# A change to a kernel

A Trainium2 kernel in raw Bass. Each change is traced through the code before it is run; then its result is given, and at the end why.

## The inputs

From the reference program:

~~~python
D_MODEL = 1024
BATCH = 1
SEQ = 256
DEPTH = 1
SSM_EXPAND = 2
SSM_D_INNER = SSM_EXPAND * D_MODEL
SSM_HEAD_DIM = 64
SSM_HEADS = SSM_D_INNER // SSM_HEAD_DIM
SSM_GROUPS = 4
SSM_STATE = 128
SSM_CONV = 4
SSM_CHUNK = 128
SSM_CONV_DIM = SSM_D_INNER + 2 * SSM_GROUPS * SSM_STATE
ATT_HEADS = 16
ATT_HEAD_DIM = 64
ATT_WIDTH = ATT_HEADS * ATT_HEAD_DIM
IDX_HEADS = 8
IDX_HEAD_DIM = 64
TOPK_MAX = 256
Q_BLOCK = 128
NEG_INF = -1e30
MEM_LEN = 256
X_HEADS = 4
X_HEAD_DIM = D_MODEL // X_HEADS
MOE_GROUPS = 4
MOE_EXPERTS_PER_GROUP = 8
MOE_EXPERTS = MOE_GROUPS * MOE_EXPERTS_PER_GROUP
MOE_TOPK = 2
MOE_HIDDEN = 512
EPS = 1e-6
IN_SPLIT_SIZES = (SSM_D_INNER, SSM_CONV_DIM, SSM_HEADS,
                  ATT_WIDTH, ATT_HEAD_DIM, ATT_HEAD_DIM,
                  IDX_HEADS * IDX_HEAD_DIM, IDX_HEAD_DIM, IDX_HEADS,
                  D_MODEL, D_MODEL)
D_IN_PROJ = sum(IN_SPLIT_SIZES)
kernel_name = "hybrid_ssd_dsa_hmoe_block"
~~~

The reference program's inputs, by name, type and shape:

~~~text
x: float32 [1, 256, 1024]
mem: float32 [1, 256, 1024]
norm_mix: float32 [1, 1024]
w_in: float32 [1, 1024, 8936]
conv_w: float32 [1, 3072, 4]
conv_b: float32 [1, 3072]
dt_bias: float32 [1, 32]
a_log: float32 [1, 32]
d_skip: float32 [1, 32]
ssm_norm: float32 [1, 2048]
w_ssm_out: float32 [1, 2048, 1024]
w_att_out: float32 [1, 1024, 1024]
w_mix_out: float32 [1, 1024, 1024]
norm_x: float32 [1, 1024]
norm_mem: float32 [1, 1024]
w_xq: float32 [1, 1024, 1024]
w_xkv: float32 [1, 1024, 2048]
w_xo: float32 [1, 1024, 1024]
norm_moe: float32 [1, 1024]
w_rg: float32 [1, 1024, 4]
b_rg: float32 [1, 4]
w_re: float32 [1, 1024, 32]
b_re: float32 [1, 32]
w_e_gate: float32 [1, 32, 1024, 512]
w_e_up: float32 [1, 32, 1024, 512]
w_e_down: float32 [1, 32, 512, 1024]
norm_final: float32 [1024]
~~~

## The kernel

This version passes the check below. Parts that the changes do not touch are left out, as marked.

~~~python
import concourse.bass as bass
from concourse import mybir
from contextlib import ExitStack
F32 = mybir.dt.float32
F32R = mybir.dt.float32r
I32 = mybir.dt.int32
ACT = mybir.ActivationFunctionType
ALU = mybir.AluOpType
AXX = mybir.AxisListType.X
P = 128
SEQ, D = 256, 1024
NT = SEQ // P
# ... lines 13 to 17 left out
X_HEADS = 4
EXPERTS, GROUPS, PER_GROUP, HID = 32, 4, 8, 512
CAP = 64
PAIRS = EXPERTS // 2
MAX_PASSES = SEQ // CAP
# ... lines 23 to 25 left out
RING = 5
# ... lines 27 to 34 left out
def hybrid_block(nc, x, mem, norm_mix, w_in, conv_w, conv_b, dt_bias, a_log, d_skip, ssm_norm,
# ... lines 36 to 38 left out
    with ctx:
# ... lines 40 to 44 left out
        KB = 1024
# ... lines 46 to 65 left out
        a_hi = place("a_hi", [P, 8, SEQ], "bc", F32R)
        qT = place("qT", [P, 8, SEQ], "q")
        a_lo = place("a_lo", [P, 8, SEQ], "q", F32R)
        xres = place("xres", [P, NT, D], "x")
# ... lines 70 to 90 left out
        comb_all = place("comb_all", [P, NT, MAX_PASSES * EXPERTS], "misc", skip=16 * KB)
# ... lines 92 to 100 left out
        st = sb("st", [P, 480])
# ... lines 102 to 109 left out
        vx = memn
# ... lines 111 to 123 left out
        pXT = flat_work[:, 2048:3072].rearrange("p (n w) -> p n w", n=2)
# ... lines 125 to 154 left out
        S = place("S", [P, NT, 4, CAP], "work", F32R)
# ... lines 156 to 159 left out
        bank = [ctx.enter_context(nc.psum_tensor(f"bank{i}", [P, 512], F32)) for i in range(8)]
# ... lines 161 to 178 left out
        ms_ready = sem("ms_ready")
        rstd_done = sem("rstd_done")
        xn_ready = sem("xn_ready")
# ... lines 182 to 202 left out
        r_ready, seg_ready, dec_ready, m_ready, y_ready, y_used = (
            sem(n) for n in ("r_ready", "seg_ready", "dec_ready", "m_ready", "y_ready", "y_used"))
        yg_ready, sq_ready, ssq_mm, ssq_rows = (sem(n) for n in ("yg_ready", "sq_ready", "ssq_mm", "ssq_rows"))
        y_hi_done, y_lo_done = sem("y_hi_done"), sem("y_lo_done")
        pv_lo, mix_ready, mix_hi, mix_lo, xo_lo = (
            sem(n) for n in ("pv_lo", "mix_ready", "mix_hi", "mix_lo", "xo_lo"))
        gn_ms, gn_rstd = sem("gn_ms"), sem("gn_rstd")
        xs_ready, xmx_ready, xexp_done, xpn_ready, xpt_ready, xpt_evac, xo_ready, xo_evac = (
            sem(n) for n in ("xs_ready", "xmx_ready", "xexp_done", "xpn_ready", "xpt_ready", "xpt_evac",
                             "xo_ready", "xo_evac"))
        rl_ready, rexp_in, rexp_done, rmask, rpos = (
            sem(n) for n in ("rl_ready", "rexp_in", "rexp_done", "rmask", "rpos"))
        counts_read, comb_ready = sem("counts_read"), sem("comb_ready")
        route_ready = sem("route_ready")
        m_sel, m_gath, m_xg, m_silu, m_h, m_tr, m_ht, m_ts, m_st, m_yhi, m_ylo, m_sc = (
            sem("moe_" + n) for n in ("selected", "gathered", "xg", "silu", "h", "transposed", "hT", "slots_turned", "slots_out",
                                      "y_hi", "y_lo", "scattered"))
        xn_hi_done, xn_lo_done = sem("xn_hi_done"), sem("xn_lo_done")
        group_used, down_left = sem("group_used"), sem("down_left")
        residual_in = sem("residual_in")
# ... lines 223 to 228 stand in the diff
            g = 6 * pair + off
            if g == 1:
                return MOE_RING, 16
            return turn_of(g) % MOE_RING, 16 * (turn_of(g) // MOE_RING + 1)
        def loop_place(j, o, off):
            g = turn_of(LOOPED) + 6 * o + off
# ... lines 235 to 237 left out
            return s, 16 * (past + each.index(6 * o + off) + 1) + 16 * len(each) * j
        steps = (["k", "ki", "tm"] + [f"qi{b}" for b in range(4)] + [f"bc{b}" for b in range(8)]
# ... lines 240 to 242 left out
                 + [f"vx{c}{i}" for c in range(2) for i in range(NT)] + [f"qx{b}" for b in range(8)]
                 + [f"xo{c}{i}" for c in range(2) for i in range(NT)])
        STEP = {s: n for n, s in enumerate(steps)}
        by_dve = [s[:2] in ("ao", "so", "mo", "xo") for s in steps]
# ... lines 247 to 250 left out
        def wait_evac(eng, name_or_n):
            n = STEP[name_or_n] if isinstance(name_or_n, str) else name_or_n
            if by_dve[n]:
                eng.wait_ge(evac_dve, sum(by_dve[:n + 1]))
            elif by_conv[n]:
                eng.wait_ge(conv_done, n - CONV_0 + 1)
            else:
                eng.wait_ge(evac_act, sum(by_act[:n + 1]))
# ... lines 259 to 306 left out
        def _(sp):
# ... lines 308 to 332 left out
            for i in range(NT):
                sp.dma_start(xres[:, i, :], x[0, P * i:P * i + P, :]).then_inc(x_in, 16)
            sp.dma_start(g_mix, norm_mix[0, :].rearrange("(p t) -> p t", t=KT)).then_inc(gmix_in, 16)
            for n, (name, src, k) in enumerate(units):
                if n >= RING:
                    wait_used(sp, n - RING)
                dst = raw_w[:, n % RING, 0:unit_len(n)].rearrange("p (t n) -> p t n", t=k)
                if n < len(PIECES):
                    for d0, s0, w in PIECES[n]:
                        sp.dma_start(dst[:, :, d0:d0 + w], cols(w_in, s0, w)).then_inc(landed[n], 16)
                else:
                    sp.dma_start(dst, src).then_inc(landed[n % RING], 16)
                if n == 2:
                    for dst, src in small_dmas:
                        sp.dma_start(dst, src).then_inc(prm_in, 16)
                if name == "ao3":
                    sp.wait_ge(y_ready, 16)
                    for i in range(NT):
                        sp.dma_start(memx[:, i, :], mem[0, P * i:P * i + P, :]).then_inc(mem_in, 16)
                if name == "so4":
                    sp.wait_ge(proj_ready, STEP["g15"] + 1)
                    for i in range(NT):
                        sp.dma_start(xres[:, i, :], x[0, P * i:P * i + P, :]).then_inc(x_in, 16)
# ... lines 356 to 358 left out
                if name == "vx00":
                    sp.wait_ge(mix_ready, 8)
                    first_load(2, 0)
                    first_load(2, 1)
                if name == "xo00":
                    first_load(3, 0)
            def over_ring(g, a, raw_slot=None, hi_slot=None):
# ... lines 366 to 372 stand in the diff
            over_ring(5, 1, hi_slot=2)
            over_ring(6, 0, raw_slot=0)
            over_ring(6, 1, raw_slot=1)
            over_ring(7, 0, raw_slot=2)
# ... lines 377 to 381 left out
            sp.wait_ge(rl_ready, 2)
            first_load(9, 0)
            sp.wait_ge(residual_in, 1)
            sp.wait_ge(xn_lo_done, NT)
            first_load(8, 1)
            for g in range(MOE_RING + 1, MOE_GROUPS):
                sp.wait_ge(group_used, 1 if g == MOE_RING + 1 else g - MOE_RING + 1)
                for a in range(2):
                    load_part(turn_of(g) % MOE_RING, a, 2 * (g // 6) + a, *load_of(g % 6), by_columns=g >= MOE_GROUPS - 2)
            sp.wait_ge(route_ready, 1)
            n_pass = sp.value_load(n_it[0:1, 1:2], min_val=1, max_val=MAX_PASSES)
            with sp.If(n_pass > 1):
                with sp.Fori(1, n_pass) as r:
                    with sp.Fori(0, PAIRS // 2) as j:
                        for m in range(12):
                            used = m - 9 if m >= 9 else m + 9 - 12 if m < 3 else m - 12
                            sp.wait_ge(group_used, MOE_GROUPS * r + 12 * j + used + 1)
                            for a in range(2):
                                load_part((turn_of(LOOPED) + m) % MOE_RING, a, 4 * j + 2 * (m // 6) + a, *load_of(m % 6),
                                          by_columns=m >= 10)
            for i in range(NT):
                sp.wait_ge(f_out, i + 1)
                sp.dma_start(out[0, P * i:P * i + P, :], outb[:, i, :]).then_inc(stored, 16)
            sp.wait_ge(stored, 16 * NT)
        @block.gpsimd
        def _(pool):
            chain = [0]
            def link(ins):
                chain[0] += 1
                ins.then_inc(pool_chain, 1)
                pool.wait_ge(pool_chain, chain[0])
# ... lines 413 to 415 left out
            nc.gpsimd.memset(st[:, 470:474], 0.0).then_inc(ident_ready, 1)
# ... lines 417 to 423 left out
            nc.gpsimd.memset(st[:, 475:476], 0.0).then_inc(consts, 1)
# ... lines 425 to 461 left out
            def gate_y(b):
                pool.wait_ge(y_used, b + 1)
# ... lines 464 to 482 left out
        def _(act):
            chain = [0]
            def link(ins):
                chain[0] += 1
                ins.then_inc(act_chain, 1)
                act.wait_ge(act_chain, chain[0])
# ... lines 489 to 500 left out
            def transposed_hi(dst):
                for i in range(NT):
                    for q in range(2):
                        g = group[0]
                        act.wait_ge(tr_gain, g + 1)
                        nc.scalar.activation(dst[:, 4 * q:4 * q + 4, P * i:P * i + P],
                                             tr_tmp[:, g % 2, :].rearrange("p (k t) -> p k t", k=4), ACT.Copy)\
                            .then_inc(tr_hi, 1)
                        group[0] += 1
            def norm_stats(n, src, junk_to, between=None):
                for i in range(NT):
                    last = nc.scalar.activation(junk_to[:, i, :], src[:, i, :], ACT.Square,
                                                accum_out=st[:, 4 * n + i:4 * n + i + 1])
                last.then_inc(ssq_done, 1)
                if between is not None:
                    split_hi_through(between)
                act.wait_ge(ms_ready, n + 1)
                nc.scalar.activation(st[:, 4 * n + 2:4 * n + 4], st[:, 4 * n + 2:4 * n + 4], ACT.Sqrt)\
                    .then_inc(rstd_done, 1)
            def warm_sqrt():
                nc.scalar.activation(st[:, 474:475], st[:, 470:471], ACT.Sqrt)
            def norm_stats_by_tile(prefix, n, junk_to):
                warm_sqrt()
                for c in range(2):
                    for i in range(NT):
                        wait_evac(act, f"{prefix}{c}{i}")
                        k = 140 + 4 * (n - 2) + 2 * i + c
                        last = nc.scalar.activation(junk_to[:, i, 512 * c:512 * c + 512],
                                                    xres[:, i, 512 * c:512 * c + 512], ACT.Square,
                                                    accum_out=st[:, k:k + 1])
# ... lines 531 to 540 stand in the diff
                    split_hi_through(UN[FIRST_STEP[name]] + 2)
                act.wait_ge(proj_ready, n + 1)
                src = bank[bank_no[n]][:, 0:SEQ] if src is None else src
                nc.scalar.activation(dst, src, ACT.Copy, scale=scale).then_inc(evac_act, 1)
# ... lines 545 to 547 left out
            norm_stats(0, xres, xn0)
# ... lines 549 to 557 left out
            nc.scalar.activation(st[:, 160:224], st[:, 160:224], ACT.Exp).then_inc(dt_exp, 1)
# ... lines 559 to 570 left out
            def conv_out(n):
                act.wait_ge(conv_done, n + 1)
                dst = bc[:, n, :] if n < 8 else ysT[:, n - 8, :]
                nc.scalar.activation(dst, cacc[:, n % 4, :], ACT.Silu).then_inc(conv_silu, 1)
# ... lines 575 to 584 left out
            for n, name in enumerate(xbc):
# ... lines 586 to 588 left out
                if n == 14:
                    act.wait_ge(acs_ready, 1)
                    nc.scalar.activation(acs_rows[:, :], bank[6][:, 128:384], ACT.Copy).then_inc(acs_hi, 1)
# ... lines 592 to 606 left out
            def values_hi(b):
                act.wait_ge(pv_ready, b + 1)
                nc.scalar.activation(a_hi[:, b, :], bank[6 + b % 2][:, 0:SEQ], ACT.Copy).then_inc(pv_evac, 1)
# ... lines 610 to 664 left out
            norm_stats(1, memx, memn, between=UN["ao2"] + 2)
            act.wait_ge(gn_ms, 1)
            nc.scalar.activation(rs_bc, rs_bc, ACT.Sqrt).then_inc(gn_rstd, 1)
            split_hi_through(UN["ao3"] + 2)
            transposed_hi(u_hi)
            for b in range(8):
                split_hi_through(UN[f"so{b}"] + 2)
                if b >= 1:
                    act.wait_ge(mix_ready, b)
                    nc.scalar.activation(a_hi[:, b - 1, :], mix_tmp[:, (b - 1) % 2, :], ACT.Copy).then_inc(mix_hi, 1)
            act.wait_ge(mix_ready, 8)
            nc.scalar.activation(a_hi[:, 7, :], mix_tmp[:, 1, :], ACT.Copy).then_inc(mix_hi, 1)
# ... lines 677 to 680 left out
            def mem_values(c):
                for i in range(NT):
                    n = STEP[f"vx{c}{i}"]
                    evac(f"vx{c}{i}", vx[:, i, 512 * c:512 * c + 512], src=bank[n % 2][:, :])
            mem_values(0)
            transposed_hi(a_hi)
# ... lines 687 to 692 stand in the diff
                    act.wait_ge(xmx_ready, n + 1)
                    if h >= 2:
                        act.wait_ge(xpt_ready, h - 1)
                    nc.scalar.activation(pX[:, 2 * (h % 2) + i, 0:256], bank[4 + i][:, 0:256], ACT.Exp,
# ... lines 697 to 710 stand in the diff
                act.wait_ge(rstd_done, 5 + i)
                nc.scalar.activation(xn_hi[:, i, :, :], xres[:, i, :].rearrange("p (c k) -> p k c", k=KT), ACT.Copy,
                                     scale=st[:, 14 + i:15 + i]).then_inc(xn_hi_done, 1)
            act.wait_ge(rexp_in, 1)
            nc.scalar.activation(rt[:, 80:88], rt[:, 80:88], ACT.Exp).then_inc(rexp_done, 1)
            act.wait_ge(rexp_in, 2)
            nc.scalar.activation(rt[:, 256:320], rt[:, 256:320], ACT.Exp).then_inc(rexp_done, 1)
            act.wait_ge(xpt_ready, X_HEADS)
            act.dma_start(gain_f, norm_final.rearrange("(o d) -> o d", o=1).to_broadcast([P, D]))\
                .then_inc(gainf_in, 16)
            def silu_and_y_hi(used, by_columns, left):
                act.wait_ge(group_used, used + 2)
                nc.scalar.activation(hs, bank[4][:, :], ACT.Silu).then_inc(m_silu, 1)
                for c in range(2):
                    if c == 1 or by_columns:
# ... lines 726 to 728 left out
                    nc.scalar.activation(y_pair_hi[:, c, :], bank[2 + c][:, :], ACT.Copy).then_inc(m_yhi, 1)
            for n in range(PAIRS - 2):
                silu_and_y_hi(6 * n, False, n + 1)
            act.wait_ge(route_ready, 1)
            n_more = act.value_load(n_it[0:1, 2:3], min_val=1, max_val=PAIRS // 2 * (MAX_PASSES - 1) + 1)
# ... lines 734 to 744 left out
            for i in range(NT):
                act.wait_ge(f_ms, i + 1)
                nc.scalar.activation(st[:, 136 + i:137 + i], st[:, 136 + i:137 + i], ACT.Sqrt).then_inc(f_rstd, 1)
        @block.vector
        def _(dve):
            chain = [0]
            def link(ins):
                chain[0] += 1
                ins.then_inc(dve_chain, 1)
                dve.wait_ge(dve_chain, chain[0])
            tt, ts_, stt = nc.vector.tensor_tensor, nc.vector.tensor_scalar, nc.vector.scalar_tensor_tensor
            group, split, split_groups = [0], [0], [0]
            def split_lo_through(n):
                while split[0] <= min(n, len(units) - 1):
# ... lines 759 to 762 left out
                    tt(lo_w[:, m % RING, 0:w], raw_w[:, m % RING, 0:w], hi_w[:, m % HI_RING, 0:w].bitcast(F32),
                       ALU.subtract).then_inc(lo_done, 1)
# ... lines 765 to 768 left out
            def norm_rows(n, src, dst):
# ... lines 770 to 772 left out
                nc.vector.reciprocal(st[:, c + 2:c + 4], st[:, c + 2:c + 4]).then_inc(ms_ready, 1)
                dve.wait_ge(rstd_done, n + 1)
                for i in range(NT):
                    ts_(dst[:, i, :], src[:, i, :], st[:, c + 2 + i:c + 3 + i], None, ALU.mult).then_inc(xn_ready, 1)
            def columns_of(i, gain, hiT, loT, tiles=1):
                def low(i, q, g):
                    dve.wait_ge(tr_hi, g + 1)
                    blk = (slice(None), slice(4 * q, 4 * q + 4), slice(P * i, P * i + P))
                    tt(loT[blk], tr_tmp[:, g % 2, :].rearrange("p (k t) -> p k t", k=4), hiT[blk].bitcast(F32),
                       ALU.subtract).then_inc(tr_evac, 1)
# ... lines 783 to 798 left out
            def rows_turned(c, i):
                g = group[0]
                dve.wait_ge(tr_ready, g + 1)
                nc.vector.tensor_copy(tT[:, 4 * c:4 * c + 4, P * i:P * i + P],
                                      bank[2 + g % 2][:, :].rearrange("p (k t) -> p k t", k=4)).then_inc(tr_evac, 1)
                group[0] += 1
# ... lines 805 to 826 left out
            stt(e1, dt, -2.0, r, ALU.mult, ALU.add).then_inc(dt_exp_in, 1)
# ... lines 828 to 845 left out
            for b in range(4):
# ... lines 847 to 858 left out
                nc.vector.tensor_copy(st[:, 472:473], st[:, 473:474]).then_inc(idx_used, 1)
# ... lines 860 to 868 left out
            def cb_out(g):
# ... lines 870 to 873 left out
                tt(cbm[:, g, 256:384], ps[:, 256:384], tri[:, :], ALU.mult).then_inc(cb_done, 1)
            def decay_biases():
# ... lines 876 to 880 left out
                tt(bias3[:, 1, :], bias3[:, 1, :], bias3[:, 0, :], ALU.add).then_inc(acs_done, 1)
# ... lines 882 to 902 left out
            for j in range(4):
# ... lines 904 to 907 left out
                if j == 1:
                    link(ts_(selm[:, :], isc[:, :], TAKEN, -1.0, ALU.is_equal, ALU.add))
                    stt(selm[:, :], selm[:, :], -NEG, caus[:, :], ALU.mult, ALU.add).then_inc(mask_ready, 1)
# ... lines 911 to 916 left out
            def softmax_in(b):
                dve.wait_ge(sc_ready, b + 1)
                c = 72 + 4 * (b % 2)
                for a in range(2):
# ... lines 921 to 924 left out
                    tt(pb, bank[4 + a][:, 0:384], albi[:, a, :], ALU.add).then_inc(sc_used, 1)
                dve.wait_ge(sc_used, 2 * b + 2)
                for a in range(2):
# ... lines 928 to 930 left out
                    last = nc.vector.tensor_reduce(out=st[:, c + 2 * a + 1:c + 2 * a + 2], in_=pb[:, 128:384],
                                                   axis=AXX, op=ALU.max, negate=True)
                last.then_inc(mx_ready, 1)
            def sums(b):
                c = 80 + 4 * (b % 2)
                dve.wait_ge(exp_done, b + 1)
                nc.vector.reciprocal(st[:, c + 16:c + 20], st[:, c:c + 4]).then_inc(rcp_ready, 1)
# ... lines 938 to 956 left out
            def y_out(b):
                dve.wait_ge(y_ready, b + 1)
                stt(ysT[:, b, :], ysT[:, b, :], dskip[:, b:b + 1], bank[6 + b % 2][:, 0:SEQ], ALU.mult, ALU.add)\
                    .then_inc(y_used, 1)
# ... lines 961 to 996 left out
            def att_gate(b):
# ... lines 998 to 1001 left out
                tt(gates[:, 8 + b, :], bank[n % 2][:, 0:SEQ], gates[:, 8 + b, :], ALU.mult).then_inc(evac_dve, 1)
            for b in range(8):
                att_gate(b)
                if b == 1:
                    dve.wait_ge(ssq_mm, 4)
                    nc.vector.tensor_copy(rs_bc, bank[2][:, 0:SEQ]).then_inc(ssq_rows, 1)
                if b == 2:
                    dve.wait_ge(ssq_mm, 5)
                    link(ts_(rs_bc, bank[2][:, SEQ:2 * SEQ], 1.0 / (32 * D_INNER), EPS, ALU.mult, ALU.add))
                    nc.vector.reciprocal(rs_bc, rs_bc).then_inc(gn_ms, 1)
# ... lines 1012 to 1019 left out
            for b in range(8):
                n = STEP[f"so{b}"]
                split_lo_through(UN[f"so{b}"] + 2)
                link(tt(gates[:, b, :], gates[:, b, :], rs_bc, ALU.mult))
# ... lines 1024 to 1029 left out
                tt(m, bank[n % 2][:, 0:SEQ], gates[:, b, :], ALU.mult).then_inc(evac_dve, 1)
                wait_evac(dve, n)
                tt(m, m, gates[:, 8 + b, :], ALU.add).then_inc(mix_ready, 1)
                dve.wait_ge(mix_hi, b + 1)
                tt(a_lo[:, b, :], m, a_hi[:, b, :].bitcast(F32), ALU.subtract).then_inc(mix_lo, 1)
            def residual_add(prefix, c, i):
                n = STEP[f"{prefix}{c}{i}"]
                dve.wait_ge(proj_ready, n + 1)
                d = xres[:, i, 512 * c:512 * c + 512]
                tt(d, bank[n % 2][:, :], d, ALU.add).then_inc(evac_dve, 1)
                split_lo_through(UN[f"{prefix}00"] + 3 + 2 * c + i)
            def inverse_mean_of_rows(nn, i):
                dve.wait_ge(ssq_done, 2 * nn - 1 + i)
                r, k = st[:, 4 * nn + 2 + i:4 * nn + 3 + i], 140 + 4 * (nn - 2) + 2 * i
                inverse_mean(r, st[:, k:k + 1], st[:, k + 1:k + 2]).then_inc(ms_ready, 1)
                return r
            def residual_and_norm(prefix, nn, dst):
                split_lo_through(UN[f"{prefix}00"] + 2)
# ... lines 1048 to 1058 stand in the diff
            residual_and_norm("mo", 2, xn1)
            split_lo_through(UN["vx10"])
            columns_of(0, g_x, a_hi, a_lo, NT)
            split_lo_through(UN["qx0"])
# ... lines 1063 to 1073 stand in the diff
                    dve.wait_ge(xs_ready, n + 1)
                    nc.vector.tensor_reduce(out=st[:, 104 + n:105 + n], in_=bank[4 + i][:, 0:256], axis=AXX,
                                            op=ALU.max, negate=True).then_inc(xmx_ready, 1)
                for i in range(NT):
                    n = NT * h + i
                    dve.wait_ge(xexp_done, n + 1)
                    link(nc.vector.reciprocal(st[:, 120 + n:121 + n], st[:, 112 + n:113 + n]))
                    pb = pX[:, 2 * (h % 2) + i, 0:256]
# ... lines 1082 to 1088 stand in the diff
                    cross_lo(h - 1)
            cross_lo(X_HEADS - 1)
            split_lo_through(UN["xo00"] + 2)
            residual_add("xo", 0, 0)
            residual_add("xo", 0, 1)
            for i in range(NT):
                rows_turned(0, i)
            residual_add("xo", 1, 0)
            inverse_mean_of_rows(3, 0)
            residual_add("xo", 1, 1)
            for i in range(NT):
                rows_turned(1, i)
            inverse_mean_of_rows(3, 1)
            iota_b = iota64[:, :].unsqueeze(1).to_broadcast([P, 4, CAP])
            def select(turn):
                for i in range(NT):
                    pc = pos_all[:, i, bass.ds(4 * turn, 4)].unsqueeze(2).to_broadcast([P, 4, CAP])
                    last = tt(S[:, i, :, :], iota_b, pc, ALU.is_equal)
                last.then_inc(m_sel, 1)
            def rows_lo(i):
                dve.wait_ge(xn_hi_done, i + 1)
                stt(xn_lo[:, i, :, :], xres[:, i, :].rearrange("p (c k) -> p k c", k=KT), st[:, 14 + i:15 + i],
                    xn_hi[:, i, :, :].bitcast(F32), ALU.mult, ALU.subtract).then_inc(xn_lo_done, 1)
            def per_tile(c0, n):
                return rt[:, c0:c0 + NT * n].rearrange("p (i n) -> p i n", i=NT)
            def over(v, n):
                return v.unsqueeze(2).to_broadcast([P, NT, n])
            L, gmx, tmp2, ge, oh_g = per_tile(0, 36), rt[:, 72:74], rt[:, 76:78], per_tile(80, 4), per_tile(88, 4)
            top8, first2, pen = per_tile(96, 8), per_tile(112, 8), per_tile(448, 4)
            em, em_left, e_exp, msk, cmb = (per_tile(128 + 64 * k, EXPERTS) for k in range(5))
            most, passes, scale2, sum2 = rt[:, 500:501], rt[:, 501:502], rt[:, 456:458], rt[:, 458:460]
            link(nc.vector.memset(first2, TAKEN))
            for i in range(NT):
                dve.wait_ge(rl_ready, i + 1)
                dve.wait_ge(rstd_done, 5 + i)
# ... lines 1124 to 1126 left out
            link(nc.vector.tensor_reduce(out=gmx, in_=glog, axis=AXX, op=ALU.max))
            link(tt(oh_g, glog, over(gmx, GROUPS), ALU.is_equal))
            link(tt(oh_g, oh_g, rev4.unsqueeze(1).to_broadcast([P, NT, GROUPS]), ALU.mult))
            link(nc.vector.tensor_reduce(out=tmp2, in_=oh_g, axis=AXX, op=ALU.max))
            link(tt(oh_g, oh_g, over(tmp2, GROUPS), ALU.is_equal))
            link(ts_(pen, oh_g, -1.0, -NEG, ALU.add, ALU.mult))
            link(tt(em.rearrange("p i (g e) -> p i g e", g=GROUPS),
                    L[:, :, 4:36].rearrange("p i (g e) -> p i g e", g=GROUPS),
                    pen.unsqueeze(3).to_broadcast([P, NT, GROUPS, PER_GROUP]), ALU.add))
# ... lines 1136 to 1143 left out
            ts_(msk, em_left, TAKEN, None, ALU.is_equal).then_inc(rmask, 1)
            tt(ge, glog, over(gmx, GROUPS), ALU.subtract).then_inc(rexp_in, 1)
            tt(e_exp, em, top8[:, :, 0:1].to_broadcast([P, NT, EXPERTS]), ALU.subtract).then_inc(rexp_in, 1)
            rows_lo(0)
            dve.wait_ge(rmask, 1)
            dve.wait_ge(rpos, 1)
            link(tt(pos_all[:, :, 0:EXPERTS], bank[5][:, 0:64].rearrange("p (i n) -> p i n", i=NT), msk, ALU.mult))
# ... lines 1151 to 1166 stand in the diff
                        ALU.add)
                nc.vector.memset(pos_all[:, :, MAX_PASSES * EXPERTS:], -1000.0)
                dve.wait_ge(counts_read, 1)
                link(ts_(passes, most, CAP + 0.5, 1.0, ALU.is_gt, ALU.add))
                for k in range(2, MAX_PASSES):
                    link(stt(passes, most, CAP * k + 0.5, passes, ALU.is_gt, ALU.add))
                ts_(n_it[:, 0:1], passes, float(PAIRS), None, ALU.mult)
                ts_(n_it[:, 2:3], passes, float(PAIRS // 2), float(1 - PAIRS // 2), ALU.mult, ALU.add)
                nc.vector.tensor_copy(n_it[:, 1:2], passes).then_inc(route_ready, 1)
            def gathered_out(turn, first_bank=(2, 3, 2, 3)):
                for q in range(4):
                    dve.wait_ge(m_gath, 4 * turn + q + 1)
                    gb = g_moe[:, 2 * q:2 * q + 2].unsqueeze(2).to_broadcast([P, 2, 4 * CAP])
                    tt(xg[:, 2 * q:2 * q + 2, :], bank[first_bank[q]][:, :].rearrange("p (k j) -> p k j", k=2), gb,
                       ALU.mult).then_inc(m_xg, 1)
            def slots_out(n, o, scattered=None):
                dve.wait_ge(m_ts, n + 1)
                if scattered is not None:
# ... lines 1185 to 1189 left out
            def pair_of_experts(n, o, scattered, used, left, next_turn=None, by_columns=False):
                slots_out(n, o, scattered)
                if next_turn is not None:
                    select(next_turn)
                dve.wait_ge(m_st, n + 1)
                dve.wait_ge(m_silu, n + 1)
                dve.wait_ge(group_used, used + 4)
                stt(hh, hs, slot_w[:, o:o + 1], bank[5][:, :], ALU.mult, ALU.mult).then_inc(m_h, 1)
                dve.wait_ge(m_tr, n + 1)
                nc.vector.tensor_copy(hT[:, :, :], bank[4][:, :].rearrange("p (k j) -> p k j", k=4)).then_inc(m_ht, 1)
                if next_turn is not None:
                    gathered_out(next_turn)
                for c in range(2):
                    if c == 1 or by_columns:
                        dve.wait_ge(group_used, used + 5 + c)
                    else:
# ... lines 1206 to 1212 stand in the diff
                                n // 2 + 1 if n % 2 == 1 and n < PAIRS - 3 else None)
                if n == 0:
                    dve.wait_ge(route_ready, 1)
            n_more = dve.value_load(n_it[0:1, 2:3], min_val=1, max_val=PAIRS // 2 * (MAX_PASSES - 1) + 1)
            with dve.Fori(0, n_more) as j:
                select(j + PAIRS // 2 - 1)
                gathered_out(j + PAIRS // 2 - 1, (4, 5, 4, 5))
                for o in range(2):
                    n = 2 * j + PAIRS - 2 + o
                    pair_of_experts(n, o, n - 1, 12 * j + LOOPED + 6 * o, j + PAIRS - 1, by_columns=o == 1)
            for i in range(NT):
                dve.wait_ge(f_ssq, i + 1)
                inverse_mean(st[:, 136 + i:137 + i], st[:, 128 + 2 * i:129 + 2 * i], st[:, 129 + 2 * i:130 + 2 * i])\
                    .then_inc(f_ms, 1)
            dve.wait_ge(gainf_in, 16)
            for i in range(NT):
                dve.wait_ge(f_rstd, i + 1)
                for c in range(2):
                    last = stt(outb[:, i, 512 * c:512 * c + 512], acc_bank[i][c][:, :], st[:, 136 + i:137 + i],
# ... lines 1232 to 1234 left out
        def _(pe):
            mm, tp = nc.tensor.matmul, nc.tensor.transpose
# ... lines 1237 to 1244 left out
            u_parts, m_parts, a_parts, y_parts = (u_hi, u_lo), (u_hi, m_lo), (a_hi, a_lo), (y_hi, y_lo)
            def transposes_of(xn, i, split=True):
                pe.wait_ge(xn_ready, group[0] // 2 + 1)
# ... lines 1248 to 1270 left out
            def tm_steps(prefix, c, act_parts, sem=None, halves=None, between=None):
                banks = {}
                for half in range(2):
                    w = use_unit(f"{prefix}{c}{half}")
                    if sem is not None:
                        pe.wait_ge(sem, halves[half])
                    if half == 1 and between is not None:
                        between()
                    for i in range(NT):
                        if half == 0:
                            banks[i] = bank_of(f"{prefix}{c}{i}")
                        for k in range(4):
                            last = product(banks[i][:, :], [x[:, 4 * half + k, P * i:P * i + P] for x in act_parts],
                                           [x[:, k, :] for x in w], half == 0 and k == 0, half == 1 and k == 3)
                        if half == 1:
                            last.then_inc(proj_ready, 1)
# ... lines 1287 to 1298 left out
            mm(bank[5][:, 0:16], sel2[:, :], drow[:, :], start=True, stop=True).then_inc(prm_tr, 1)
# ... lines 1300 to 1424 left out
            for b in range(16):
# ... lines 1426 to 1433 left out
                if b >= 2:
                    pe.wait_ge(y_used, b - 1)
# ... lines 1436 to 1444 left out
            for b in range(8):
# ... lines 1446 to 1450 left out
                if b == 2:
                    pe.wait_ge(ssq_rows, 1)
                    mm(bank[2][:, SEQ:2 * SEQ], ones[:, :], rs_bc, start=True, stop=True).then_inc(ssq_mm, 1)
# ... lines 1454 to 1469 left out
            tm_steps("vx", 0, m_parts)
            transposes(xn1)
            tm_steps("vx", 1, m_parts)
            pe.wait_ge(tr_evac, 12)
            for b in range(8):
                if b % 2 == 0:
                    w = use_unit(f"qx{b // 2}")
                fm_step(f"qx{b}", w, P * (b % 2), a_parts)
            wait_evac(pe, "qx7")
            def x_scores(h):
                for i in range(NT):
# ... lines 1481 to 1484 left out
                    for c in range(2):
                        last = mm(bank[4 + i][:, 0:256], qxT[:, 2 * h + c, P * i:P * i + P], kxT[:, 2 * h + c, :],
# ... lines 1487 to 1489 left out
            for h in range(X_HEADS):
                if h + 1 < X_HEADS:
# ... lines 1492 to 1494 left out
                    pe.wait_ge(xpt_evac, h)
                for m in range(2):
                    for i in range(NT):
                        last = tp(bank[2][:, 256 * m + P * i:256 * m + P * i + P],
# ... lines 1499 to 1514 stand in the diff
                pe.wait_ge(tr_evac, g - 1)
                for k in range(4):
                    last = tp(bank[2 + g % 2][:, P * k:P * k + P], xres[:, i, 512 * c + P * k:512 * c + P * k + P], ident[:, :])
                last.then_inc(tr_ready, 1)
                group[0] += 1
            def router_logits(c, i):
                pe.wait_ge(tr_evac, 13 + 2 * c + i)
                for k in range(4 * c, 4 * c + 4):
# ... lines 1523 to 1530 stand in the diff
            for c in range(2):
                for i in range(NT):
                    router_logits(c, i)
            def residual_sum(i, c):
                return mm(acc_bank[i][c][:, :], ident[:, :], xres[:, i, 512 * c:512 * c + 512], start=True,
# ... lines 1536 to 1540 left out
            mm(bank[5][:, 0:32], tri[:, :], m_t[:, 0, :], start=True, stop=True)
            mm(bank[5][:, 32:64], ones[:, :], m_t[:, 0, :], start=True, stop=False)
            mm(bank[5][:, 32:64], tri[:, :], m_t[:, 1, :], start=False, stop=True)
            mm(bank[5][:, 64:96], ones[:, :], m_t[:, 0, :], start=True, stop=False)
            mm(bank[5][:, 64:96], ones[:, :], m_t[:, 1, :], start=False, stop=True).then_inc(rpos, 1)
            residual_sum(1, 1).then_inc(residual_in, 1)
            def gather(turn, b0=2):
                pe.wait_ge(m_sel, turn + 1)
                for q in range(4):
                    if q >= 2:
                        pe.wait_ge(m_xg, 4 * turn + q - 1)
                    for k in (2 * q, 2 * q + 1):
                        for i in range(NT):
                            for part in (xn_hi, xn_lo):
                                last = mm(bank[b0 + q % 2][:, 256 * (k % 2):256 * (k % 2) + 256], part[:, i, k, :], S[:, i, :, :],
                                          start=(i == 0 and part is xn_hi), stop=(i == NT - 1 and part is xn_lo))
                    last.then_inc(m_gath, 1)
            def first_gather():
                pe.wait_ge(m_sel, 1)
                pe.wait_ge(xn_hi_done, NT)
                for part in (xn_hi, xn_lo):
                    if part is xn_lo:
                        pe.wait_ge(xn_lo_done, NT)
                    for q in range(4):
                        if part is xn_hi and q == 3:
# ... lines 1566 to 1572 stand in the diff
                            last.then_inc(m_gath, 1)
            def first_layer(ps, where, off, o, rows_at=None):
                for h in range(2):
                    s, landed_at = where(off + h)
# ... lines 1577 to 1584 stand in the diff
                                      w[:, k % (KT // 2), :], start=(k == 0), stop=(k == KT - 1))
                    last.then_inc(group_used, 1)
            def slots_turned(n, o):
                for i in range(NT):
                    tp(bank[2][:, P * i:P * i + P], S[:, i, 2 * o:2 * o + 2, :].bitcast(F32), ident[:, :])
                for i in range(NT):
                    last = mm(bank[2][:, 256:258], S[:, i, 2 * o:2 * o + 2, :].bitcast(F32), comb_all[:, i, bass.ds(2 * n, 2)],
                              start=(i == 0), stop=(i == NT - 1))
                last.then_inc(m_ts, 1)
            def scatter(o, i, cols=(0, 1)):
                for c in cols:
                    for y in (y_pair_hi, y_pair_lo):
                        last = mm(acc_bank[i][c][:, :], ST[o][:, i, :], y[:, c, :], start=False, stop=False,
                                  skip_group_check=True)
                return last
            def second_layer(where):
                for h in range(2):
# ... lines 1602 to 1604 left out
                    for c in range(2):
                        for k in (2 * h, 2 * h + 1):
                            for a in range(2):
                                w = moe_slot[s][a][:, :].rearrange("p (t n) -> p t n", t=2)
                                last = mm(bank[2 + c][64 * a:64 * a + 64, :], hT[:, k, CAP * a:CAP * a + CAP],
# ... lines 1610 to 1624 left out
            def pair_of_experts(n, o, where, rows_at=None, first=False, next_turn=None, by_columns=False):
                if not first:
                    pe.wait_ge(m_ht, n)
                first_layer(bank[4], where, GATE, o, rows_at)
                if first:
                    pe.wait_ge(comb_ready, 1)
                else:
                    pe.wait_ge(m_yhi, 2 * n)
                    pe.wait_ge(m_ylo, 2 * n)
                slots_turned(n, o)
                first_layer(bank[5], where, UP, o)
                if not first:
                    scatter(1 - o, 0)
                pe.wait_ge(m_h, n + 1)
                for k in range(4):
                    last = tp(bank[4][:, P * k:P * k + P], hh[:, k::4], ident[:, :])
                last.then_inc(m_tr, 1)
                if not first:
                    scatter(1 - o, 1).then_inc(m_sc, 1)
                pe.wait_ge(m_st, n + 1)
                if next_turn is not None:
                    gather(next_turn)
                    pe.wait_ge(m_xg, 4 * next_turn + 4)
                pe.wait_ge(m_ht, n + 1)
                if by_columns:
                    second_layer_by_columns(where)
# ... lines 1651 to 1659 stand in the diff
            with pe.Fori(0, n_more) as j:
# ... lines 1661 to 1667 stand in the diff
                for i in range(NT):
                    scatter(1, i, (c,)).then_inc(moe_done, 1)
_INS = ["x", "mem", "norm_mix", "w_in", "conv_w", "conv_b", "dt_bias", "a_log", "d_skip", "ssm_norm",
        "w_ssm_out", "w_att_out", "w_mix_out", "norm_x", "norm_mem", "w_xq", "w_xkv", "w_xo", "norm_moe",
# ... lines 1672 to 1690 left out
~~~

## The check

Each version is built for the chip and then run in the instruction-level simulator with its race detector on. The run must end, and the outputs must be finite and agree with the reference within bounds. A version can fail by a data race, a semaphore race, a deadlock, NaN or inf, wrong values, a read of memory that it has not written, or a refusal by the build. The simulator fills memory that was never written with NaN and refuses most reads of bytes that still belong to an earlier tile.

## Change 1, to the kernel above

~~~diff
--- before.py
+++ after.py
@@ -223,6 +223,7 @@
         moe_done, f_ssq, f_ms, f_rstd, f_out, stored = (
             sem(n) for n in ("moe_done", "f_ssq", "f_ms", "f_rstd", "f_out", "stored"))
         GATE, UP, DOWN = 0, 2, 4
+        FIRST_ROWS = (4, 2, 3, 5)
         def turn_of(g):
             return g if g == 0 else g - 1
         def ring_place(pair, off):
@@ -366,7 +367,7 @@
                 wait_used(sp, max(n for n in range(len(units)) if raw_slot == n % RING or hi_slot == n % HI_RING))
                 first_load(g, a)
             over_ring(3, 1, raw_slot=3)
-            sp.wait_ge(xo_ready, 2 * X_HEADS)
+            sp.wait_ge(xo_ready, X_HEADS)
             first_load(4, 0)
             first_load(4, 1)
             over_ring(5, 0, raw_slot=4)
@@ -531,10 +532,10 @@
                         if c == 1:
                             last.then_inc(ssq_done, 1)
                         split_hi_through(UN[f"{prefix}00"] + 3 + 2 * c + i)
-                        if c == 1:
-                            act.wait_ge(ms_ready, 2 * n - 1 + i)
-                            r = st[:, 4 * n + 2 + i:4 * n + 3 + i]
-                            nc.scalar.activation(r, r, ACT.Sqrt).then_inc(rstd_done, 1)
+                for i in range(NT):
+                    act.wait_ge(ms_ready, 2 * n - 1 + i)
+                    r = st[:, 4 * n + 2 + i:4 * n + 3 + i]
+                    nc.scalar.activation(r, r, ACT.Sqrt).then_inc(rstd_done, 1)
             def evac(name, dst, scale=1.0, src=None):
                 n = STEP[name]
                 if name in FIRST_STEP:
@@ -687,6 +688,10 @@
             mem_values(1)
             for b in range(8):
                 evac(f"qx{b}", qxT[:, b, :], scale=(D // X_HEADS) ** -0.5)
+            def cross_hi(h):
+                act.wait_ge(xo_ready, h + 1)
+                nc.scalar.activation(a_hi[:, 2 * h:2 * h + 2, :], bank[6 + h % 2][:, :].rearrange("p (c t) -> p c t", c=2),
+                                     ACT.Copy).then_inc(xo_evac, 1)
             for h in range(X_HEADS):
                 for i in range(NT):
                     n = NT * h + i
@@ -697,14 +702,8 @@
                                          bias=st[:, 104 + n:105 + n],
                                          accum_out=st[:, 112 + n:113 + n]).then_inc(xexp_done, 1)
                 if h >= 1:
-                    for c in range(2):
-                        act.wait_ge(xo_ready, 2 * (h - 1) + c + 1)
-                        nc.scalar.activation(a_hi[:, 2 * (h - 1) + c, :], bank[6 + c][:, 0:SEQ], ACT.Copy)\
-                            .then_inc(xo_evac, 1)
-            for c in range(2):
-                act.wait_ge(xo_ready, 2 * (X_HEADS - 1) + c + 1)
-                nc.scalar.activation(a_hi[:, 2 * (X_HEADS - 1) + c, :], bank[6 + c][:, 0:SEQ], ACT.Copy)\
-                    .then_inc(xo_evac, 1)
+                    cross_hi(h - 1)
+            cross_hi(X_HEADS - 1)
             split_hi_through(UN["xo00"] + 2)
             norm_stats_by_tile("xo", 3, xn2)
             for i in range(NT):
@@ -1048,11 +1047,11 @@
                 for c in range(2):
                     for i in range(NT):
                         residual_add(prefix, c, i)
-                        if c == 1:
-                            wait_evac(dve, f"{prefix}{c}{i}")
-                            r = inverse_mean_of_rows(nn, i)
-                            dve.wait_ge(rstd_done, 2 * nn - 1 + i)
-                            ts_(dst[:, i, :], xres[:, i, :], r, None, ALU.mult).then_inc(xn_ready, 1)
+                for i in range(NT):
+                    wait_evac(dve, f"{prefix}1{i}")
+                    r = inverse_mean_of_rows(nn, i)
+                    dve.wait_ge(rstd_done, 2 * nn - 1 + i)
+                    ts_(dst[:, i, :], xres[:, i, :], r, None, ALU.mult).then_inc(xn_ready, 1)
             for j in range(4):
                 split_lo_through(UN[f"kx{j}"] + 2)
             dve.wait_ge(x_in, 64)
@@ -1063,11 +1062,9 @@
             for j in range(4):
                 split_lo_through(UN[f"qx{j}"] + 2)
             def cross_lo(h):
-                for c in range(2):
-                    b = 2 * h + c
-                    dve.wait_ge(xo_evac, b + 1)
-                    tt(a_lo[:, b, :], bank[6 + c][:, 0:SEQ], a_hi[:, b, :].bitcast(F32), ALU.subtract)\
-                        .then_inc(xo_lo, 1)
+                dve.wait_ge(xo_evac, h + 1)
+                tt(a_lo[:, 2 * h:2 * h + 2, :], bank[6 + h % 2][:, :].rearrange("p (c t) -> p c t", c=2),
+                   a_hi[:, 2 * h:2 * h + 2, :].bitcast(F32), ALU.subtract).then_inc(xo_lo, 1)
             for h in range(X_HEADS):
                 for i in range(NT):
                     n = NT * h + i
@@ -1082,7 +1079,7 @@
                     ts_(pb, pb, st[:, 120 + n:121 + n], None, ALU.mult).then_inc(xpn_ready, 1)
                 dve.wait_ge(xpt_ready, h + 1)
                 if h >= 1:
-                    dve.wait_ge(xo_ready, 2 * h)
+                    dve.wait_ge(xo_ready, h)
                 nc.vector.tensor_copy(pXT[:, 0, 0:256], bank[2][:, 0:256])
                 nc.vector.tensor_copy(pXT[:, 1, 0:256], bank[2][:, 256:512]).then_inc(xpt_evac, 1)
                 if h >= 1:
@@ -1151,16 +1148,17 @@
             select(0)
             nc.vector.tensor_reduce(out=most, in_=bank[5][:, 64:96], axis=AXX, op=ALU.max).then_inc(counts_read, 1)
             rows_lo(1)
-            dve.wait_ge(rexp_done, 2)
-            link(nc.vector.tensor_reduce(out=tmp2, in_=ge, axis=AXX, op=ALU.add))
-            link(tt(cmb, e_exp, msk, ALU.mult))
-            link(nc.vector.tensor_reduce(out=sum2, in_=cmb, axis=AXX, op=ALU.add))
-            link(tt(scale2, sum2, tmp2, ALU.mult))
-            link(nc.vector.reciprocal(scale2, scale2))
-            link(tt(cmb, cmb, over(scale2, EXPERTS), ALU.mult))
-            for k in range(MAX_PASSES):
-                last = nc.vector.tensor_copy(comb_all[:, :, EXPERTS * k:EXPERTS * k + EXPERTS], cmb)
-            last.then_inc(comb_ready, 1)
+            def combine_weights():
+                dve.wait_ge(rexp_done, 2)
+                link(nc.vector.tensor_reduce(out=tmp2, in_=ge, axis=AXX, op=ALU.add))
+                link(tt(cmb, e_exp, msk, ALU.mult))
+                link(nc.vector.tensor_reduce(out=sum2, in_=cmb, axis=AXX, op=ALU.add))
+                link(tt(scale2, sum2, tmp2, ALU.mult))
+                link(nc.vector.reciprocal(scale2, scale2))
+                link(tt(cmb, cmb, over(scale2, EXPERTS), ALU.mult))
+                for k in range(MAX_PASSES):
+                    last = nc.vector.tensor_copy(comb_all[:, :, EXPERTS * k:EXPERTS * k + EXPERTS], cmb)
+                last.then_inc(comb_ready, 1)
             def later_passes():
                 for k in range(1, MAX_PASSES):
                     ts_(pos_all[:, :, EXPERTS * k:EXPERTS * k + EXPERTS], pos_all[:, :, 0:EXPERTS], -1.0 * CAP * k, None,
@@ -1206,7 +1204,8 @@
                         dve.wait_ge(down_left, left)
                     dve.wait_ge(m_yhi, 2 * n + 1 + c)
                     tt(y_pair_lo[:, c, :], bank[2 + c][:, :], y_pair_hi[:, c, :].bitcast(F32), ALU.subtract).then_inc(m_ylo, 1)
-            gathered_out(0, (2, 3, 4, 5))
+            gathered_out(0, FIRST_ROWS)
+            combine_weights()
             later_passes()
             for n in range(PAIRS - 2):
                 pair_of_experts(n, n % 2, n - 1 if n >= 2 else None, 6 * n, n + 1,
@@ -1499,16 +1498,16 @@
                                   pX[:, 2 * (h % 2) + i, P * m:P * m + P], ident[:, :])
                 last.then_inc(xpt_ready, 1)
                 pe.wait_ge(xpt_evac, h + 1)
+                if h == 0:
+                    pe.wait_ge(y_used, 16)
+                elif h >= 2:
+                    pe.wait_ge(xo_lo, h - 1)
                 for c in range(2):
-                    if h == 0:
-                        pe.wait_ge(y_used, 16)
-                    else:
-                        pe.wait_ge(xo_lo, 2 * (h - 1) + c + 1)
                     for m in range(2):
                         f0 = 256 * h + P * c
-                        last = mm(bank[6 + c][:, 0:SEQ], vx[:, m, f0:f0 + P], pXT[:, m, 0:256],
+                        last = mm(bank[6 + h % 2][:, 256 * c:256 * c + 256], vx[:, m, f0:f0 + P], pXT[:, m, 0:256],
                                   start=(m == 0), stop=(m == 1))
-                    last.then_inc(xo_ready, 1)
+                last.then_inc(xo_ready, 1)
             def rows_turned(c, i):
                 g = group[0]
                 wait_evac(pe, f"xo{c}{i}")
@@ -1523,8 +1522,8 @@
                     last = mm(bank[4 + i][:, 0:36], tT[:, k, P * i:P * i + P], wr[:, k, :], start=(k == 0), stop=(k == KT - 1))
                 if c == 1:
                     last.then_inc(rl_ready, 1)
-            tm_steps("xo", 0, a_parts, xo_lo, (4, 8))
-            tm_steps("xo", 1, a_parts, xo_lo, (4, 8), between=lambda: [rows_turned(0, i) for i in range(NT)])
+            tm_steps("xo", 0, a_parts, xo_lo, (2, 4))
+            tm_steps("xo", 1, a_parts, xo_lo, (2, 4), between=lambda: [rows_turned(0, i) for i in range(NT)])
             pe.wait_ge(xexp_done, 8)
             for i in range(NT):
                 rows_turned(1, i)
@@ -1566,7 +1565,7 @@
                             pe.wait_ge(counts_read, 1)
                         for k in (2 * q, 2 * q + 1):
                             for i in range(NT):
-                                last = mm(bank[2 + q][:, 256 * (k % 2):256 * (k % 2) + 256], part[:, i, k, :], S[:, i, :, :],
+                                last = mm(bank[FIRST_ROWS[q]][:, 256 * (k % 2):256 * (k % 2) + 256], part[:, i, k, :], S[:, i, :, :],
                                           start=(part is xn_hi and k % 2 == 0 and i == 0),
                                           stop=(part is xn_lo and k % 2 == 1 and i == NT - 1), skip_group_check=True)
                         if part is xn_lo:
@@ -1577,8 +1576,8 @@
                     for a in range(2):
                         pe.wait_ge(moe_landed[s][a], landed_at)
                     for k in range(KT // 2 * h, KT // 2 * h + KT // 2):
-                        if rows_at is not None and k in (0, 6):
-                            pe.wait_ge(m_xg, rows_at + (3 if k == 0 else 4))
+                        if rows_at is not None and k in rows_at:
+                            pe.wait_ge(m_xg, rows_at[k])
                         for a in range(2):
                             w = moe_slot[s][a][:, :].rearrange("p (t n) -> p t n", t=KT // 2)
                             last = mm(ps[64 * a:64 * a + 64, :], xg[:, k, P * o + CAP * a:P * o + CAP * a + CAP],
@@ -1651,9 +1650,8 @@
                 else:
                     second_layer(where)
             first_gather()
-            pe.wait_ge(m_xg, 4)
             for n in range(PAIRS - 2):
-                pair_of_experts(n, n % 2, lambda off: ring_place(n, off), first=n == 0,
+                pair_of_experts(n, n % 2, lambda off: ring_place(n, off), rows_at={2 * q: q + 1 for q in range(4)} if n == 0 else None, first=n == 0,
                                 next_turn=n // 2 + 1 if n % 2 == 1 and n < PAIRS - 3 else None)
             pe.wait_ge(route_ready, 1)
             n_more = pe.value_load(n_it[0:1, 2:3], min_val=1, max_val=PAIRS // 2 * (MAX_PASSES - 1) + 1)
@@ -1661,7 +1659,8 @@
                 gather(j + PAIRS // 2 - 1, 4)
                 for o in range(2):
                     pair_of_experts(2 * j + PAIRS - 2 + o, o, lambda off: loop_place(j, o, off),
-                                    rows_at=4 * j + 4 * (PAIRS // 2 - 1) if o == 0 else None, by_columns=o == 1)
+                                    rows_at={k: 4 * j + 4 * (PAIRS // 2 - 1) + q for k, q in ((0, 3), (6, 4))}
+                                    if o == 0 else None, by_columns=o == 1)
             for c in range(2):
                 pe.wait_ge(m_yhi, 4 * n_more + 2 * PAIRS - 5 + c)
                 pe.wait_ge(m_ylo, 4 * n_more + 2 * PAIRS - 5 + c)
~~~

### Trace

1. The hunks, in order.
   - A new tuple `FIRST_ROWS = (4, 2, 3, 5)` holds bank numbers.
   - SP's wait before `first_load(4, ·)` goes from `2 * X_HEADS` to `X_HEADS` on `xo_ready`.
   - ACT `norm_stats_by_tile`: the two Sqrts move behind all four squares (`ms_ready`, `rstd_done`, `st`).
   - ACT `cross_hi(h)`: one copy per head from `bank[6 + h % 2]`, 512 columns, into two blocks of `a_hi`; `xo_evac` now counts heads.
   - DVE `residual_and_norm`: the norm loop runs after all four adds.
   - DVE `cross_lo`: one subtract per head; `xo_lo` counts heads. The `pXT` guard becomes `xo_ready >= h`.
   - The combine weights move into `combine_weights()`, run after `gathered_out(0, FIRST_ROWS)`.
   - PE cross values: both halves go into one bank per head, with new waits and one increment.
   - `tm_steps("xo")` halves become (2, 4).
   - `first_gather` writes `bank[FIRST_ROWS[q]]`.
   - `rows_at` becomes a dict, `pe.wait_ge(m_xg, 4)` goes, and pair 0 gets `{0:1, 2:2, 4:3, 6:4}`.

2. Norm order, prefix "mo", nn=2. ACT squares (0,0), (0,1), (1,0), (1,1), with `ssq_done` reaching 3 and 4 at the last two, given 1 and 2 from norms 0 and 1. It then waits `ms_ready` 3, Sqrt (`rstd_done` 3), waits 4, Sqrt. DVE adds all four tiles, then waits `ssq_done` 3, increments `ms_ready` to 3, waits `rstd_done` 3, scales tile 0, and repeats with 4. Could either side need the other earlier? Squares need only `evac_dve`, which the adds give without waiting on the norm. The lo splits after an add need ACT's split for the same number, issued after that tile's square and before any Sqrt. No cycle exists.

3. Is the junk output `xn1` overwritten safely? DVE writes `dst[:, i, :]` after `rstd_done`, which comes from an ACT instruction behind every square. The Trainium skill's PSUM page describes the ScalarE queue as strict FIFO, and the `ssq_done` wait covers that tile's last square as well. `xres` tile 0 is read after `wait_evac(dve, "mo10")`, whose count includes (0,0). This closes.

4. Prefix "xo", n=3. DVE is unchanged: add (1,0), inverse mean waiting `ssq_done` 5, add (1,1), two turns, inverse mean waiting 6. ACT squares (1,0) to 5, then waits for `xo11` to be evacuated. DVE reaches that add after `ssq_done` 5, without needing `rstd_done`. ACT squares to 6, then waits `ms_ready` 5 and 6. Sqrt of `st[14]` and `st[15]` yields `rstd_done` 5 and 6, the values that `xn_hi` and the router wait for. There is no deadlock.

5. Cross attention on PE. h=0: `y_used` 16, bank 6, c=0 in columns 0:256, c=1 in 256:512, one increment to 1. Does the second `start` spoil the first group? The skill's PSUM page says `first_mm` clears bits and not data; the c=0 group has already stopped at m=1, so its data stands. h=1: bank 7 with no new wait; bank 7's prior user was covered by `y_used` 16, which the same PE queue had already passed. h=2: bank 6 again, `xo_lo >= 1`, which is `cross_lo(0)`, itself behind `xo_evac` 1. h=3: bank 7, `xo_lo >= 2`. Both readers of each bank are thus finished.

6. The other side. ACT at h=1 does its exps, then `cross_hi(0)` waits `xo_ready` 1. DVE at h=1 waits `xo_ready` 1 before overwriting `pXT`, so both halves of head 0's product have read it; then `xo_evac` 1 and `xo_lo` 1. At h=2 PE waits `xpt_evac` 3 and `xo_lo` 1; DVE gave the latter in h=1 and gives the former after `xo_ready` 2. The last trip: `cross_hi(3)` waits 4, `cross_lo(3)` waits `xo_evac` 4. Can ACT and DVE meet in one bank? `cross_lo(h)` waits for that head's ACT copy, and the next ACT copy reads the other bank; ACT reading bank 6 for head 2 needs `xo_ready` 3, behind `xo_lo` 1. No collision.

7. Consumers of the recounted semaphores. `tm_steps` half 0 reads blocks 0..3, which are heads 0 and 1: `xo_lo` 2. Half 1 reads blocks 4..7: 4. SP's `xo_ready` 4 is all heads, as 8 was before. The shapes agree: a 512-column bank viewed as [P, 2, 256] against two blocks of SEQ=256. The subtract has a single PSUM tensor input, which is legal.

8. `first_gather` now puts q=0..3 in banks 4, 2, 3, 5. Is bank 4 free when q=0 starts? Router logits lie in `bank[4][:, 0:36]`; DVE reads them before the linked routing chain that leads to `select(0)`, whose `m_sel` 1 PE waits for. Banks 2 and 3 were last read by `rows_turned` on DVE, earlier still. Bank 5 stays at q=3, behind `counts_read`. Each bank gets one `start` on its first matmul; the odd k columns find clear bits and overwrite, and the lo parts add. `gathered_out(0, FIRST_ROWS)` reads the same map.

9. Pair 0 without `m_xg` 4. Gate writes bank 4 from k=0, behind `m_xg` 1: DVE has evacuated q=0, and that is bank 4. k=2 waits 2, k=4 waits 3, k=6 waits 4, each before `xg[:, 2q]` and `xg[:, 2q+1]` are read. While gate runs, DVE reads banks 2, 3 and 5, never 4. After gate, `m_xg` is at least 4, so `slots_turned` in bank 2 and the up layer in bank 5 are clear. In the dynamic loop the dict gives k=0 the value 4j+28+3 and k=6 the value 4j+28+4, the old expressions; for o=1 it is None.

10. The moved combine block. Could PE wait on `comb_ready` in something DVE needs first? `gathered_out(0)` needs `m_gath` 1..4 from `first_gather`, which needs `m_sel`, `xn_hi_done`, `xn_lo_done` 2 and `counts_read`, all issued earlier on DVE or ACT. PE waits `comb_ready` only before `slots_turned(0)`; DVE waits `m_ts` only after the block and `later_passes`. Does another writer reach its inputs in `rt`? `later_passes` already read `most` from `rt` after the gather output, and no printed line between writes `ge`, `e_exp` or `msk`. SP's `first_load(8, 1)` after `xn_lo_done` was already unordered with this block, so the move opens no new gate for that load. The placement lines of `rt` and `xg` are left out.

11. Weighing: every recounted semaphore agrees with its waits, and each bank reuse has a reader's increment in front. The riskiest new access is the gate layer's write to bank 4 while the other rows still drain, closed by `pe.wait_ge(m_xg, rows_at[k])` with `rows_at[0] = 1`. The second is head 1's unguarded write to bank 7, closed by the earlier `y_used` 16. The forecast is a pass, with residual risk in the omitted placements.

Verdict before the run: it passes the check (chance of passing: 88 in 100).

### Result

The version passed the check. It also gave the right result on a Trainium2 chip.

## Why change 1 passed

A near version failed with a data race:

~~~text
PsumBankConflict: PSUM bank conflict (core 0): PE WRITE(bank4) and the earlier DVE READ(bank4) both use PSUM bank 4, partitions 0-31, and nothing orders them: the earlier instruction is DVE instruction #780 and engine PE is only synchronized with DVE instructions through #779.
Prior Instruction I-3502 : DVE TensorTensor wait:S[moe_gathered]>=R[DVE_tmp_3499] out=[dt.float32@xg_101_set+1024:[[2048, 128], [1, 512]]] in=[dt.float32@bank4_set:[[512, 128], [1, 512]], dt.float32@prm_set+164:[[448, 128], [1, 2], [0, 256]]] op=AluOpType.mult  update:S[moe_xg]++1
[cut]
~~~

From that version to this one:

~~~diff
--- before.py
+++ after.py
@@ -1577,6 +1577,6 @@
                         pe.wait_ge(moe_landed[s][a], landed_at)
                     for k in range(KT // 2 * h, KT // 2 * h + KT // 2):
-                        if rows_at is not None and k % 2 == 0:
-                            pe.wait_ge(m_xg, rows_at + k // 2 + 1)
+                        if rows_at is not None and k in rows_at:
+                            pe.wait_ge(m_xg, rows_at[k])
                         for a in range(2):
                             w = moe_slot[s][a][:, :].rearrange("p (t n) -> p t n", t=KT // 2)
@@ -1652,5 +1652,5 @@
             first_gather()
             for n in range(PAIRS - 2):
-                pair_of_experts(n, n % 2, lambda off: ring_place(n, off), rows_at=0 if n == 0 else None, first=n == 0,
+                pair_of_experts(n, n % 2, lambda off: ring_place(n, off), rows_at={2 * q: q + 1 for q in range(4)} if n == 0 else None, first=n == 0,
                                 next_turn=n // 2 + 1 if n % 2 == 1 and n < PAIRS - 3 else None)
             pe.wait_ge(route_ready, 1)
@@ -1660,5 +1660,6 @@
                 for o in range(2):
                     pair_of_experts(2 * j + PAIRS - 2 + o, o, lambda off: loop_place(j, o, off),
-                                    rows_at=4 * j + 4 * (PAIRS // 2 - 1) if o == 0 else None, by_columns=o == 1)
+                                    rows_at={k: 4 * j + 4 * (PAIRS // 2 - 1) + q for k, q in ((0, 3), (6, 4))}
+                                    if o == 0 else None, by_columns=o == 1)
             for c in range(2):
                 pe.wait_ge(m_yhi, 4 * n_more + 2 * PAIRS - 5 + c)
~~~

The easiest place to break was the gate layer's first write to bank 4 when the late row groups have not all been evacuated. In the dynamic loop, DVE runs `gathered_out(j + PAIRS // 2 - 1, (4, 5, 4, 5))`, so bank 4 is read twice, at q=0 and q=2. `gather` makes PE wait only for the second `m_xg` of the turn. The passing dict gives k=0 the value base + 3, with base 4j + 28, which follows the q=2 read; k=6 gets base + 4.

The near version waited `rows_at + k // 2 + 1`, which is base + 1 at k=0. PE was then synchronized only through the q=1 read, #779. The message names #780, a read of bank 4 that writes `xg` at +1024, which is 4 × 256 and so q=2. Its register-valued wait fits the loop. Pair 0 may wait for one group at k=0, because `FIRST_ROWS` holds bank 4 once, at q=0.

The rule that a bank needs its reader's completion before another engine writes it stands in the message and on the Trainium skill's PSUM page, which says the chip raises `PSUM_COLLISION`. The near version on a chip: not run.

The trace in hindsight. The forecast was right. Step 9 decided it. For pair 0 it showed that `m_xg` 1 frees bank 4 and that the later groups lie in banks 2, 3 and 5. For the loop it gave the right values, 4j+28+3 and 4j+28+4, but closed on "the old expressions". It did not say that bank 4 is read again at q=2 there, which is why k=0 needs 3; that is the near version's fault, and the passing version does not have it. Step 10 rested on the left-out placement of `rt` and `xg`, and step 8 on the partly left-out reads of the router logits; the result settles both doubts for this run.

To carry over. When a consumer's waits are made finer while one function serves several bank maps, take each map and find the last read of the bank that the consumer's first matmul overwrites. The first wait must cover that read as well as the operand it feeds, unless something the same queue has already passed covers them.
